# A change to a kernel

A Trainium2 kernel in raw Bass. Each change is traced through the code before it is run; then its result is given, and at the end why.

## The inputs

From the reference program:

~~~python
D_MODEL = 2048
BATCH = 1
SEQ = 256
DEPTH = 1
GRID_W = 64
CTX_LEN = 256
HA = 8
DK_A = 128
DV_A = 128
WK_A = HA * DK_A
WA = HA * DV_A
CHUNK_A = 64
POOL_WINDOWS = (2, 4, 8, 16)
N_POOL = 4
POOL_GW = 256
WB = N_POOL * POOL_GW
HQ = 8
HKV = 2
GQ = HQ // HKV
HD = 128
WC = HQ * HD
WINDOW = 128
BLOCK_Q = 128
ROPE_THETA = 10000.0
N_BRANCH = 3
BRANCH_W = 1024
D_FF = 4 * D_MODEL
N_ADA = 6
LN_EPS = 1e-5
RMS_EPS = 1e-6
ALPHA = (2.0 * DEPTH) ** 0.25
BETA = (8.0 * DEPTH) ** -0.25
COL_AQ = 0
COL_AI = COL_AQ + WK_A
COL_AG = COL_AI + WA
COL_AFF = COL_AG + WA
COL_AFB = COL_AFF + WK_A
COL_B = COL_AFB + WK_A
COL_CQ = COL_B + WB
COL_CK = COL_CQ + WC
COL_CV = COL_CK + HKV * HD
COL_GATE = COL_CV + HKV * HD
N_COLS = COL_GATE + N_BRANCH * D_MODEL
kernel_name = 'hybrid_dit_hgrn2_pool_swa_trunk'
_drawn_inputs = setup_inputs
def setup_inputs(seed: int = 0) -> dict:
    key = jax.random.key(seed)
    ks = jax.random.split(key, 20)
    def nrm(k, shape, s):
        return jax.random.normal(k, shape, jnp.float32) * s
    return {
        'x': nrm(ks[0], (BATCH, SEQ, D_MODEL), 1.0),
        'c': nrm(ks[1], (BATCH, D_MODEL), 1.0),
        'ctx': nrm(ks[2], (BATCH, CTX_LEN, D_MODEL), 1.0),
        'c_ctx': nrm(ks[3], (D_MODEL,), 1.0),
        'w_ada': nrm(ks[4], (DEPTH, D_MODEL, N_ADA * D_MODEL), 0.3 * D_MODEL ** -0.5),
        'b_ada': nrm(ks[5], (DEPTH, N_ADA * D_MODEL), 0.02),
        'w_in': nrm(ks[6], (DEPTH, D_MODEL, N_COLS), D_MODEL ** -0.5),
        'hgrn_lb': nrm(ks[7], (DEPTH, 2, WK_A), 0.1),
        'hgrn_norm': 1.0 + nrm(ks[8], (DEPTH, WA), 0.1),
        'pool_w': nrm(ks[9], (DEPTH, N_POOL, POOL_GW, POOL_GW), POOL_GW ** -0.5),
        'pool_scale': 1.0 + nrm(ks[10], (DEPTH, WB), 0.1),
        'attn_sink': nrm(ks[11], (DEPTH, HQ), 0.5),
        'w_branch': nrm(ks[12], (DEPTH, N_BRANCH, BRANCH_W, D_MODEL), BRANCH_W ** -0.5),
        'w_out': nrm(ks[13], (DEPTH, D_MODEL, D_MODEL), BETA * D_MODEL ** -0.5),
        'ln1_g': 1.0 + nrm(ks[14], (DEPTH, D_MODEL), 0.1),
        'ln1_b': nrm(ks[15], (DEPTH, D_MODEL), 0.02),
        'w_ff1': nrm(ks[16], (DEPTH, D_MODEL, D_FF), D_MODEL ** -0.5),
        'w_ff2': nrm(ks[17], (DEPTH, D_FF, D_MODEL), BETA * D_FF ** -0.5),
        'ln2_g': 1.0 + nrm(ks[18], (DEPTH, D_MODEL), 0.1),
        'ln2_b': nrm(ks[19], (DEPTH, D_MODEL), 0.02),
    }
def setup_inputs(seed=0):
    import zlib
    import numpy as np
    out = dict(_drawn_inputs(seed))
    spreads = {}
    factors = {'ctx': 8.0,
     'c_ctx': 8.0,
     'b_ada': 3.76,
     'hgrn_norm': 23.758,
     'pool_scale': 8.0,
     'attn_sink': 8.0,
     'ln1_b': 2.745,
     'ln2_b': 2.931}
    for name, (base, spread) in spreads.items():
        noise = np.random.default_rng([zlib.crc32(name.encode()), seed]).standard_normal(out[name].shape)
        drawn = base * np.exp(spread * noise) if base else spread * noise
        out[name] = jnp.asarray(drawn.astype(out[name].dtype))
    for name, factor in factors.items():
        out[name] = (out[name] * factor).astype(out[name].dtype)
    return out
~~~

## The kernel

This version passes the check below. Parts that the changes do not touch are left out, as marked.

~~~python
from contextlib import ExitStack
import numpy as np
import concourse.bass as bass
from concourse import mybir
F32 = mybir.dt.float32
F32R = mybir.dt.float32r
U8 = mybir.dt.uint8
ALU = mybir.AluOpType
ACT = mybir.ActivationFunctionType
AX = mybir.AxisListType.X
P = 128
D = 2048
T = 256
C = 256
KT = D // P
PW = 512
CK = 4
HEADS = 8
HD = 128
GRID_W = 64
ALPHA = 2.0 ** 0.25
LN_EPS = 1e-5
RMS_EPS = 1e-6
SCALE = HD ** -0.5
NEG = -1e30
WINDOWS = (2, 4, 8, 16)
LEVELS = (128, 64, 32, 16, 8, 4, 2, 1, 0)
RAW = 4
EXTRA = 4
PAN_AQ, PAN_AI, PAN_AG, PAN_AF, PAN_B, PAN_CQ, PAN_CKV, PAN_GATE = 0, 2, 4, 6, 10, 12, 14, 15
V_C, V_CC, V_BADA, V_NORM, V_PSC, V_L1G, V_L1B, V_SINK, NV = (
    0, 16, 32, 128, 136, 144, 160, 176, 184)
K_ID, K_TRI, K_COS, K_SIN, K_SEL, NK = 0, 128, 384, 640, 896, 898
R_BG1, R_BG2, R_L1G, R_L1B, R_L2G, R_L2B = range(6)
SUMS = (12, 13, 14, 15, 16, 17, 18, 19, 8, 9, 10, 11, 20, 21, 22, 23)
BRANCHES = (0, 2, 1)
class Stream:
    def __init__(self):
        self.order, self.place, self.nth = [], {}, {}
        self.count = {"s": 0, "p": 0, "a": 0}
        self.split_order = []
        self.ring = RAW + EXTRA
        self.slots, self.uses, self.holder = [], [], []
    def add(self, kind, name, n, src, index):
        self.place[name, n] = at = len(self.order)
        slot = at % self.ring
        before = [m for m in range(at) if self.slots[m] == slot]
        self.slots.append(slot)
        self.uses.append(len(before) + 1)
        self.holder.append(before[-1] if before else None)
        self.nth[name, n] = self.count[kind]
        self.count[kind] += 1
        self.order.append((kind, name, n, src, index))
        if kind == "s":
            self.split_order.append((name, n))
    def slot(self, name, n):
        return self.slots[self.place[name, n]]
    def full(self, name, n):
        return 16 * self.uses[self.place[name, n]]
    def half(self, name, n, h):
        return 2 * self.nth[name, n] + h
    def following(self, name, n):
        i = self.nth[name, n] + 1
        return self.split_order[i] if i < len(self.split_order) else None
def stream():
    st = Stream()
    def panel(name, first, n, src, index):
        st.add("s", name, first + n, src, index)
    for kc in range(4):
# ... lines 70 to 73 left out
        for k in range(4):
            if kc == 3 and k == 2:
                panel("vals", 0, 3, "w_in", 4 * PAN_AI + 3)
            st.add("p", "ada", 8 * kc + 4 + k, "w_ada", 16 + 4 * kc + k)
    st.ring = RAW
    done = 0
    def summed():
        nonlocal done
        st.add("a", "sum", done, "w_ada", 4 * SUMS[done // 4] + done % 4)
        done += 1
# ... lines 84 to 115 left out
ST = stream()
class Panels:
    def __init__(self):
        self.used = self.blocks = 0
        self.emptied = {"A": 0, "V": 0}
        self.bank = {}
        self.last, self.base, self.before, self.own = {}, {}, {}, {}
    def add(self, name, first, chunks, banks, who):
        for n in range(first, first + chunks):
            for h in range(2):
                if n == first + chunks - 1 and h == 1:
                    self.base[name, first] = self.blocks
                    self.blocks += len(banks)
                    self.last[ST.half(name, n, h)] = ("blk_done", self.blocks)
                else:
                    self.used += 1
                    self.last[ST.half(name, n, h)] = ("w_used", self.used)
        self.before[name, first] = [self.bank.get(b) for b in banks]
# ... lines 134 to 137 left out
def panels():
# ... lines 139 to 146 left out
    for i in range(2):
        for n, who in enumerate("VAV"):
            pn.add("mix", 12 * i + 4 * n, 4, four, who)
    for j in range(3):
        for pp in range(4):
            pn.add("gates", 24 * j + 6 * pp, 4, (0, 1), "A")
            pn.add("gates", 24 * j + 6 * pp + 4, 2, (2, 3), "V")
    for i in range(4):
        pn.add("out", 4 * i, 4, (0, 1) if i % 2 == 0 else (2, 3), "V")
    for f in range(4):
        for i in range(4):
            pn.add("mlp", 32 * f + 4 * i, 4, four, "V")
        for i in range(4):
            pn.add("mlp", 32 * f + 16 + 4 * i, 4, (0, 1) if i % 2 == 0 else (2, 3), "V")
    return pn
PN = panels()
def build(nc, vecs, cst, rcnt, masks, xT, xtok, rows, w_ada, w_in, pool_w, w_br, w_out, w_f1, w_f2, outT):
    weights_of = {"w_ada": w_ada, "w_in": w_in, "w_br": w_br, "w_out": w_out, "w_f1": w_f1, "w_f2": w_f2}
    with ExitStack() as ctx:
        KB = 1024
        SIZE = 222 * KB + 512
        arena = ctx.enter_context(nc.sbuf_tensor("arena", [P, SIZE // 4], F32))
        base = (nc.sbuf_base - SIZE) // 32 * 32
        def at(name, shape, off, dt=F32):
            return nc.alloc_sbuf_tensor_at(name, shape, dt, offset=base + int(off))
        slots = [at(f"raw{n}", [P, CK, PW], off * KB)
                 for n, off in enumerate((0, 8, 16, 24, 160, 168, 184, 208))]
        whi = at("whi", [P, 4, 2, PW], 32 * KB, F32R)
        wlo = at("wlo", [P, 4, 2, PW], 48 * KB, F32R)
        hCL = at("hCL", [P, KT, 2, C + T], 64 * KB, F32R)
        hC, hL = hCL[:, :, :, 0:C], hCL[:, :, :, C:]
        def ctx_half(name, first, n):
            whole = at(name, [P, n, C + T], 64 * KB + first * 2 * KB)
            return whole[:, :, 0:C]
        q_t = ctx_half("q_t", 0, HEADS)
        ya = ctx_half("ya", 8, HEADS)
        cq = ctx_half("cq", 16, HEADS)
        xb = ctx_half("xb", 24, HEADS)
        pw_sb = ctx_half("pw_sb", 0, 8)
        rc_sb = ctx_half("rc_sb", 8, 4)
        gz = ctx_half("gz", 12, 4)
        g1b = ctx_half("g1b", 16, 8)
        res = at("res", [P, 2, D], 64 * KB)
        acc = at("acc", [P, 2, D], 80 * KB)
        g2b = at("g2b", [P, D], 96 * KB)
        lng = at("lng", [P, D], 112 * KB)
        lnb = at("lnb", [P, D], 120 * KB)
        xin = at("xin", [P, KT, 2, T], 128 * KB)
        lfk = at("lfk", [P, 2 * HEADS, T], 128 * KB)
        lf = at("lf", [P, 2 * HEADS, T], 144 * KB)
# ... lines 197 to 208 left out
        h4 = at("h4", [P, 2, 4, T], 184 * KB)
        am = at("am", [P, 2, PW], 192 * KB)
        ht = at("ht", [P, 2, 2, T], 196 * KB)
        mk_in = at("mk_in", [P, 7, P], 200 * KB)
# ... lines 213 to 248 left out
        main = ctx.enter_context(nc.psum_tensor("main", [P, 4, 512], F32))
        side = ctx.enter_context(nc.psum_tensor("side", [P, 4, 512], F32))
        ADA_PS = 448
        def sem(name):
            return ctx.enter_context(nc.semaphore(name))
        raw_full = [sem(f"raw_full{i}") for i in range(RAW + EXTRA)]
        x_in = [sem(f"x_in{i}") for i in range(4)]
        hi_made, lo_made, ada_used, raw_used = sem("hi_made"), sem("lo_made"), sem("ada_used"), sem("raw_used")
# ... lines 257 to 271 left out
        def head_blocks(t, g, h):
            return t[:, 4 * g:4 * g + 4].rearrange("p e (n a h) -> p (e n) a h", a=2, h=h)
        def level_blocks(t, h):
            return t.rearrange("p e (n a h) -> p (e n) a h", a=2, h=h)
        def keys_of(unit):
            return slice(384, 512) if unit % 2 == 0 else slice(256, 384)
        def heads_of(it, b):
            first = (it % 2) * PW + HD * b
            return slice(first, first + HD)
        def cols(n):
            return slice(PW * n, PW * (n + 1))
        def in_rows(t, n):
            return t[:, 2 * n:2 * n + 2]
        def as_rows(psum):
            return psum.rearrange("p (a b) -> p a b", b=C)
        def spread(n):
            return rows[n:n + 1].to_broadcast([P, D])
        block = ctx.enter_context(nc.Block())
        @block.sync
        def _(sp):
            for n, (kind, name, k, src, index) in enumerate(ST.order):
                if name == "ada" and k % 8 == 4:
                    kt = 4 * (k // 8)
                    sp.dma_start(xin[:, kt:kt + 4].rearrange("p k v t -> p (k v t)"),
                                 xT[:, kt * 2 * T:(kt + 4) * 2 * T]).then_inc(x_in[k // 8], 16)
                if ST.holder[n] is not None:
                    was, old, o, _, _ = ST.order[ST.holder[n]]
                    if was == "p":
                        sp.wait_ge(raw_used, ST.nth[old, o] + 1)
                    elif was == "s":
                        sp.wait_ge(lo_made, ST.half(old, o, 1) + 1)
                    else:
                        sp.wait_ge(ada_used, ST.nth[old, o] + 1)
                slot = ST.slots[n]
                sp.dma_start(slots[slot][:].rearrange("p a b -> p (a b)"),
                             weights_of[src][index]).then_inc(raw_full[slot], 16)
            for n in (1, 3, 5, 7):
                sp.wait_ge(y_out, n + 1)
                sp.dma_start(outT[n // 4, :, cols(n % 4)], res[:, n // 4, cols(n % 4)]).then_inc(stored, 16)
        @block.scalar
        def _(act):
            A = nc.scalar.activation
            drain = nc.scalar.drain
            def split(name, n, halves=(0, 1)):
                slot = ST.slot(name, n)
                act.wait_ge(raw_full[slot], ST.full(name, n))
                for h in halves:
                    q = ST.half(name, n, h)
                    if q >= 4:
                        which, count = PN.last[q - 4]
                        act.wait_ge(ended[which], count)
                    nc.scalar.copy(whi[:, q % 4], slots[slot][:, 2 * h:2 * h + 2]).then_inc(hi_made, 1)
            def split_after(name, n):
                if ST.following(name, n):
                    split(*ST.following(name, n))
            def blk(name, first, b):
                act.wait_ge(blk_done, PN.base[name, first] + b + 1)
            act.dma_start(vv[:], vecs).then_inc(vec_in, 16)
            act.dma_start(cs[:], cst).then_inc(cst_in, 16)
            act.wait_ge(vec_in, 16)
            A(sm[:].rearrange("p v k -> p (v k)"), vv[:, V_C:V_C + 2 * KT], ACT.Sigmoid).then_inc(silu_sig, 1)
            act.wait_ge(silu_in, 1)
            act.wait_ge(cleared, 1)
            nc.scalar.copy(sR[:, :, 0:2], sm[:].rearrange("p v k -> p k v")).then_inc(silu_hi, 1)
            def sums_out(n):
                act.wait_ge(raw_used, 4 * n + 4)
                if n >= 2:
                    act.wait_ge(am_used, n - 1)
                nc.scalar.copy(am[:, n % 2], side[:, 1 + n % 2]).then_inc(am_out, 1)
            def modulated(kc):
                for kt in range(4 * kc, 4 * kc + 4):
                    act.wait_ge(h_tmp, kt + 1)
                    nc.scalar.copy(hCL[:, kt, 0], ht[:, kt % 2].rearrange("p v t -> p (v t)")).then_inc(h_hi, 1)
            act.wait_ge(cst_in, 16)
            sums_out(0)
# ... lines 347 to 356 left out
            for n in range(3, 12):
                split_after("vals", n)
                if n % 4 == 3:
                    t = n // 4
                    for b in range(4):
                        blk("vals", 4 * t, b)
                        if t < 2:
                            dst = (vc, vl)[b // 2][:, b % 2, PW * t:PW * (t + 1)]
                        elif b < 2:
                            dst = ak[:, b]
                        else:
                            dst = av[:, 2 * (b - 2):2 * (b - 1)].rearrange("p a n -> p (a n)")
                        nc.scalar.copy(dst, main[:, b]).then_inc(freed["A"], 1)
            def key_copy(it):
                act.wait_ge(key_tr, it + 1)
                nc.scalar.copy(kcT[:], side[:, 0:2].rearrange("p a b -> p (a b)")).then_inc(key_cp, 1)
            def state_copy(it):
                act.wait_ge(st_ps, it + 1)
                nc.scalar.copy(st[:, 4 * it:4 * it + 4].rearrange("p a b -> p (a b)"), side[:, 2]).then_inc(st_cp, 1)
            def gate_log(it, b):
                L = zLs[b % 2]
                drain()
                A(L[:], z4[:, b], ACT.Abs)
                drain()
                A(L[:], L[:], ACT.Exp, scale=-1.0)
                drain()
                A(L[:], L[:], ACT.Ln, bias=1.0).then_inc(z_log, 1)
            def gate_keys(it, b):
                act.wait_ge(z_arg, it * 4 + b + 1)
                A(kctx[:, b], zLs[b % 2][:, 0:C], ACT.Exp).then_inc(key_in, 1)
            act.wait_ge(cleared, 2)
            nc.scalar.preload_act_table_set("natural_log_exp_and_others")
            for it in range(4):
# ... lines 390 to 402 left out
                for b in range(4):
                    blk("forget", 4 * it, b)
                    nc.scalar.copy(z4[:, b], main[:, b]).then_inc(freed["A"], 1)
            for k in range(8):
                split_after("query", k)
# ... lines 408 to 415 left out
                if k == 3:
                    for b in range(4):
                        blk("query", 0, b)
                        nc.scalar.copy(q_t[:, b], main[:, b, 0:T]).then_inc(freed["A"], 1)
                if k == 5:
                    key_copy(3)
                if k == 6:
                    state_copy(3)
            def inverse_rms(i):
                act.wait_ge(o_ms, i + 1)
                A(o_r[i], side[:, 0:2].rearrange("p a (c b) -> p (a c) b", b=T), ACT.Ln, scale=1.0 / HD, bias=RMS_EPS)
                drain()
                A(o_r[i], o_r[i], ACT.Exp, scale=-0.5).then_inc(o_rs, 1)
            def swap(h):
                g4 = cq[:, 4 * h:4 * h + 4]
                drain()
                nc.scalar.copy(qs[0:64], g4[64:128])
                nc.scalar.copy(qs[64:128], g4[0:64])
                nc.scalar.copy(ks[0:64, 0], ak[64:128, h, C:])
                nc.scalar.copy(ks[64:128, 0], ak[0:64, h, C:]).then_inc(at_sw, 1)
            for i in range(2):
                for k in range(12):
# ... lines 438 to 455 left out
                    if k == 7:
                        for b in range(4):
                            blk("mix", 12 * i + 4, b)
                            nc.scalar.copy(cq[:, i * 4 + b], main[:, b, 0:T]).then_inc(freed["A"], 1)
            act.wait_ge(vg_in, 2)
            swap(0)
            def gate_out(j, pp):
                first = 24 * j + 6 * pp
                for t in range(2):
                    blk("gates", first, t)
                    A(sg[:, t], main[:, t], ACT.Sigmoid).then_inc(freed["A"], 1)
            for h in range(2):
                for k in range(12):
# ... lines 469 to 478 left out
                    if 5 <= k <= 11 and k % 2 == 1:
                        e = (k - 5) // 2
                        act.wait_ge(at_o, h * 4 + e + 1)
                        nc.scalar.copy(cq[:, h * 4 + e], side[:, 3, 0:T]).then_inc(at_y, 1)
                    u = k - 3
                    if 0 <= u < 8:
# ... lines 485 to 505 left out
            for b in range(8):
                act.wait_ge(pool_ps, b // 2 * 2 + 2 if b < 6 else b + 1)
                A(xb[:, b], side[:, (b % 7) // 2, (b % 7) % 2 * T:(b % 7) % 2 * T + T], ACT.Identity,
                  scale=vv[:, V_PSC + b:V_PSC + b + 1]).then_inc(pool_y, 1)
            act.dma_start(ax[:], xtok).then_inc(ax_ld, 16)
            def merged_hi(pp):
                act.wait_ge(m_tr, pp + 1)
                src = side[:, 2 * (pp % 2):2 * (pp % 2) + 2].rearrange("p a (c b) -> p (a c) b", b=T)
                nc.scalar.copy(mR[:, 4 * pp:4 * pp + 4, 0], src).then_inc(m_hi, 1)
            for pp in range(4):
                for k in range(6):
# ... lines 517 to 525 left out
            for n in range(15):
                split_after("out", n)
                if n == 0:
                    act.wait_ge(blk_done, PN.base["gates", 70] + 2)
                    act.dma_start(lng[:], spread(R_L1G)).then_inc(ln_ld, 16)
                    act.dma_start(lnb[:], spread(R_L1B)).then_inc(ln_ld, 16)
                    merged_hi(3)
            def inverse_std(n, t):
                act.wait_ge(var_in, 2 * n + t + 1)
                A(rs[:, t:t + 1], mv[:, t, 1:2], ACT.Ln, bias=LN_EPS)
                drain()
                A(rs[:, t:t + 1], rs[:, t:t + 1], ACT.Exp, scale=-0.5).then_inc(rs_out, 1)
# ... lines 538 to 552 left out
                def affine(out, n):
                    k = 4 * q + n
                    return A(out, src[:, n], ACT.Identity, scale=mods2[:, KT + k:KT + k + 1],
                             bias=mods2[:, k:k + 1])
# ... lines 557 to 585 left out
        def _(pool):
# ... lines 587 to 589 left out
            TT = nc.gpsimd.tensor_tensor
            drain = nc.gpsimd.drain
            def two_parts(out, src, count):
                one = ones[:, 0:1].unsqueeze(2) if len(src.shape) == 3 else ones[:, 0:1]
                one = one.to_broadcast(list(src.shape))
                TT(out[0], src, one, ALU.mult)
                drain()
                TT(out[1], src, out[0].bitcast(F32), ALU.subtract).then_inc(count, 1)
            def level_args(i, k):
                h = LEVELS[k]
# ... lines 600 to 647 left out
            def group_values(h):
                nc.gpsimd.tensor_copy(avg[:], av[:, :, HD * h:HD * (h + 1)]).then_inc(at_v, 1)
# ... lines 650 to 660 left out
            def merge(j, pp):
                for t in range(2):
                    drain()
                    pool.wait_ge(freed["V"], PN.own["gates", 24 * j + 6 * pp + 4] + t + 1)
                    rows_m = m_t[:, t, cols(pp)].rearrange("p (a b) -> p a b", b=C)
                    TT(rows_m, rows_m, gz[:, 2 * t:2 * t + 2], ALU.add).then_inc(m_done, 1)
# ... lines 667 to 694 left out
            def residual_rows(t):
                pool.wait_ge(n_done[t], 4)
                pool.wait_ge(ln_ld, 32)
                TT(ax[:, t], res[:, t], lng[:], ALU.mult)
                drain()
                TT(ax[:, t], ax[:, t], lnb[:], ALU.add).then_inc(x1_done, 1)
            for f in range(4):
                for i in range(4):
                    first = 32 * f + 4 * i
                    for b in range(4):
                        drain()
                        pool.wait_ge(freed["V"], PN.own["mlp", first] + b + 1)
                        TT(sq[:, b], sq[:, b], sq[:, b], ALU.mult)
                        drain()
                        if f and i == 0 and b == 0:
                            pool.wait_ge(blk_done, PN.base["mlp", first - 4] + 2)
                        two_parts([hid[:, i * 4 + b, n] for n in range(2)], sq[:, b], hid_lo)
                if f == 0:
                    for t in range(2):
                        residual_rows(t)
        @block.vector
        def _(dve):
            TT, TS, STT = nc.vector.tensor_tensor, nc.vector.tensor_scalar, nc.vector.scalar_tensor_tensor
            drain = nc.vector.drain
            def split(name, n, halves=(0, 1)):
                slot = ST.slot(name, n)
                for h in halves:
                    q = ST.half(name, n, h)
                    dve.wait_ge(hi_made, q + 1)
                    TT(wlo[:, q % 4], slots[slot][:, 2 * h:2 * h + 2], whi[:, q % 4].bitcast(F32),
                       ALU.subtract).then_inc(lo_made, 1)
            def split_after(name, n):
                if ST.following(name, n):
                    split(*ST.following(name, n))
            def blk(name, first, b):
                dve.wait_ge(blk_done, PN.base[name, first] + b + 1)
            def ada_sum(n):
                slot, k = ST.slot("sum", n), n % 4
                dve.wait_ge(raw_full[slot], ST.full("sum", n))
                if k == 0 and n:
                    dve.wait_ge(asum_ps, n // 4)
                for j in range(CK):
                    s = sm[:, 0, k * CK + j:k * CK + j + 1]
                    if k == 0 and j == 0:
                        last = TS(asum[:], slots[slot][:, j], s, None, ALU.mult)
                    else:
                        drain()
                        last = STT(asum[:], slots[slot][:, j], s, asum[:], ALU.mult, ALU.add)
                last.then_inc(ada_used, 1)
            def gate1_out(n):
                dve.wait_ge(g1_ld, 16)
                dve.wait_ge(asum_ps, 9 + n)
                TT(in_rows(g1b, n), in_rows(g1b, n), as_rows(side[:, 2]), ALU.add).then_inc(bc_used, 1)
            def gate2_out(n):
                dve.wait_ge(g2_ld, 16)
                dve.wait_ge(asum_ps, 13 + n)
                TT(g2b[:, cols(n)], g2b[:, cols(n)], side[:, 2], ALU.add).then_inc(bc_used, 1)
# ... lines 752 to 755 left out
            def mods_out(kc):
                sh, sc = slice(4 * kc, 4 * kc + 4), slice(KT + 4 * kc, KT + 4 * kc + 4)
                dve.wait_ge(am_used, 2 * kc + 2)
                TT(mods1[:, sh], side[:, 0, 8 * kc:8 * kc + 8].rearrange("p (c v) -> p c v", v=2),
                   vv[:, V_BADA + 4 * kc:V_BADA + 4 * kc + 4].unsqueeze(2).to_broadcast([P, 4, 2]), ALU.add)
                STT(mods1[:, sc], side[:, 0, 32 + 8 * kc:40 + 8 * kc].rearrange("p (c v) -> p c v", v=2), 1.0,
                    vv[:, V_BADA + KT + 4 * kc:V_BADA + KT + 4 * kc + 4].unsqueeze(2).to_broadcast([P, 4, 2]),
                    ALU.add, ALU.add)
                drain()
            def modulate(kc):
                dve.wait_ge(x_in[kc], 16)
                def lo(k):
                    dve.wait_ge(h_hi, k + 1)
                    TT(hCL[:, k, 1], ht[:, k % 2].rearrange("p v t -> p (v t)"), hCL[:, k, 0].bitcast(F32),
                       ALU.subtract).then_inc(h_lo, 1)
# ... lines 771 to 834 left out
            def level_operands(i, k):
                t = lv[k % 2]
                dve.wait_ge(lv_exp, i * 9 + k + 1)
                if LEVELS[k]:
                    TT(t[:, 0], t[:, 0], q_t[:, 4 * i:4 * i + 4], ALU.mult).then_inc(lv_op, 1)
                else:
                    TT(t[:, 1], t[:, 0], t[:, 1], ALU.add).then_inc(lv_op, 1)
# ... lines 842 to 854 left out
            def outputs(i):
                dve.wait_ge(o_rs, i + 1)
                TT(o_r[i], o_r[i], side[:, 2:4].rearrange("p a (c b) -> p (a c) b", b=T), ALU.mult)
                drain()
                for e in range(4):
                    last = STT(ya[:, i * 4 + e], o_r[i][:, e], vv[:, i * 4 + (V_NORM + e):i * 4 + (V_NORM + e + 1)],
                               ya[:, i * 4 + e], ALU.mult, ALU.mult)
                last.then_inc(y_done, 1)
# ... lines 863 to 897 left out
            def branch_out(j, pp):
                first = 24 * j + 6 * pp + 4
                for t in range(2):
                    dve.wait_ge(freed["A"], PN.own["gates", first - 4] + t + 1)
                    blk("gates", first, t)
                    if j == 0:
# ... lines 904 to 910 left out
            for h in range(2):
                for k in range(12):
# ... lines 913 to 916 left out
                    if 0 <= u < 8:
# ... lines 918 to 927 left out
                        drain()
                        TS(c[:, 2:3], c[:, 1:2], -1.0, None, ALU.mult).then_inc(at_max, 1)
                        dve.wait_ge(at_exp, h * 8 + u + 1)
                        TT(c[:, 5:6], c[:, 3:4], c[:, 4:5], ALU.add)
                        drain()
                        nc.vector.reciprocal(c[:, 6:7], c[:, 5:6])
                        drain()
                        TS(pr[:, u % 2], pr[:, u % 2], c[:, 6:7], None, ALU.mult).then_inc(at_norm, 1)
                    if k % 6 == 5:
                        branch_out(0, 2 * h + k // 6)
# ... lines 938 to 947 left out
            def merged_lo(pp):
                dve.wait_ge(m_hi, pp + 1)
                src = side[:, 2 * (pp % 2):2 * (pp % 2) + 2].rearrange("p a (c b) -> p (a c) b", b=T)
                TT(mR[:, 4 * pp:4 * pp + 4, 1], src, mR[:, 4 * pp:4 * pp + 4, 0].bitcast(F32),
                   ALU.subtract).then_inc(m_lo, 1)
# ... lines 953 to 964 left out
            def out_rows(i, t):
                blk("out", 4 * i, t)
                out = res[:, t, cols(i)]
                TT(out.rearrange("p (a b) -> p a b", b=C), as_rows(main[:, 2 * (i % 2) + t]), in_rows(g1b, i),
                   ALU.mult).then_inc(freed["V"], 1)
                drain()
                TT(out, out, ax[:, t, cols(i)], ALU.add)
                drain()
                nc.vector.bn_stats(stat[:, t, i], out)
                if i == 3:
                    drain()
                    nc.vector.bn_aggr(mv[:, t], stat[:, t].rearrange("p a b -> p (a b)")).then_inc(var_in, 1)
# ... lines 977 to 984 left out
            def second_rows(q):
                TS(res[:, 1, cols(q)], res[:, 1, cols(q)], mv[:, 1, 0:1], rs[:, 1:2],
                   ALU.subtract, ALU.mult).then_inc(n_done[1], 1)
# ... lines 988 to 1010 left out
            def hidden_out(f, i):
                first = 32 * f + 4 * i
                for b in range(4):
                    if 16 * f + 4 * i + b >= 4:
                        dve.wait_ge(hid_lo, 16 * f + 4 * i + b - 3)
                    blk("mlp", first, b)
                    nc.vector.tensor_scalar_max(sq[:, b], main[:, b, 0:T], 0.0).then_inc(freed["V"], 1)
# ... lines 1018 to 1034 left out
            def last_rows(t):
                dve.wait_ge(rs_out, 3 + t)
                for q in range(4):
                    out = res[:, t, cols(q)]
                    drain()
                    STT(out, out, mv[:, t, 0:1], lng[:, cols(q)], ALU.subtract, ALU.mult)
                    drain()
                    STT(out, out, rs[:, t:t + 1], lnb[:, cols(q)], ALU.mult, ALU.add).then_inc(y_out, 1)
            def residual(t, i):
                drain()
                TT(acc[:, t, cols(i)], acc[:, t, cols(i)], g2b[:, cols(i)], ALU.mult)
                drain()
                STT(ax[:, t, cols(i)], ax[:, t, cols(i)], ALPHA, acc[:, t, cols(i)], ALU.mult, ALU.add)
# ... lines 1048 to 1067 left out
                        elif 32 * f + n < 127:
                            for t in range(2):
                                ff_out(f, n // 4 - 4, t)
                    if f == 3 and n == 17:
                        dve.wait_ge(x1_done, 2)
                    if f == 3 and 17 <= n < 25:
                        residual((n - 17) % 2, (n - 17) // 2)
            dve.wait_ge(ln_ld, 64)
            for t in range(2):
                ff_out(3, 3, t)
                last_rows(t)
        @block.tensor
        def _(pe):
            mm = nc.tensor.matmul
            def bank(name, first, b):
                need = PN.before[name, first][b]
                if need:
                    pe.wait_ge(freed[need[0]], need[1])
            def half_ready(name, n, h):
                q = ST.half(name, n, h)
                pe.wait_ge(lo_made, q + 1)
                return q % 4
            def three(out, w_hi, w_lo, x_hi, x_lo, start, stop):
                mm(out, w_hi, x_hi, start=start, stop=False)
                mm(out, w_hi, x_lo, start=False, stop=False)
                return mm(out, w_lo, x_hi, start=False, stop=stop)
            def features(name, first, x, lo, hi, ready=None, between=lambda k: None, middle=lambda k: None):
                for n in range(4):
                    for h in range(2):
                        if ready is not None:
                            ready(n, h)
                        par = half_ready(name, first + n, h)
                        for b in range(4):
                            if n == 0 and h == 0:
                                bank(name, first, b)
                            for j in range(2):
                                kt = 4 * n + 2 * h + j
                                w_hi, w_lo = (w[:, par, j, P * b:P * (b + 1)] for w in (whi, wlo))
                                last = three(main[:, b, 0:hi - lo], w_hi, w_lo, x[:, kt, 0, lo:hi], x[:, kt, 1, lo:hi],
                                             kt == 0, kt == 15)
                            if n == 3 and h == 1:
                                last.then_inc(blk_done, 1)
                        if n < 3 or h == 0:
                            last.then_inc(w_used, 1)
                        if h == 0:
                            middle(n)
                    between(n)
            def tokens(name, first, chunks, banks, x, ready=None, between=lambda k: None, apart=0):
                def half(n, h, t):
                    par = half_ready(name, first + n, h)
                    if n == 0 and h == 0:
                        bank(name, first, t)
                    for j in range(2):
                        kt = 4 * n + 2 * h + j
                        start, stop = kt == 0, kt == 4 * chunks - 1
                        own = slice(P * t, P * (t + 1))
                        out = main[:, banks + t]
                        mm(out, x[:, kt, 0, own], whi[:, par, j], start=start, stop=False)
                        mm(out, x[:, kt, 0, own], wlo[:, par, j], start=False, stop=False)
                        last = mm(out, x[:, kt, 1, own], whi[:, par, j], start=False, stop=stop)
                    end = n == chunks - 1 and h == 1
                    if end:
                        last.then_inc(blk_done, 1)
                    elif t == 1:
                        last.then_inc(w_used, 1)
                for n in range(chunks - apart):
                    if ready is not None:
                        ready(n)
                    for h in range(2):
                        for t in range(2):
                            half(n, h, t)
                    between(n)
                for t in range(2):
                    for n in range(chunks - apart, chunks):
                        if ready is not None and t == 0:
                            ready(n)
                        for h in range(2):
                            half(n, h, t)
            def ada_chunk(n):
                p, k = n // 4, n % 4
                slot = ST.slot("ada", n)
                pe.wait_ge(raw_full[slot], ST.full("ada", n))
                if k == 0 and p >= 2:
                    pe.wait_ge(am_out, p - 1)
                for j in range(CK):
                    group = slice(32 * j, 32 * j + 32)
                    last = mm(side[group, 1 + p % 2], sR[:, k * CK + j], slots[slot][:, j], start=k == 0, stop=k == 3,
                              tile_position=(0, 32 * j), skip_group_check=True)
                last.then_inc(raw_used, 1)
            def turn(p):
                pe.wait_ge(am_out, p + 1)
                first = 32 * (p % 2) + 8 * (p // 2)
                for b in range(4):
                    last = mm(side[:, 0, first + 2 * b:first + 2 * b + 2], am[:, p % 2, P * b:P * (b + 1)],
                              cs[:, K_SEL:K_SEL + 2], start=True, stop=True)
                last.then_inc(am_used, 1)
# ... lines 1164 to 1176 left out
            def inputs_ready(n, h):
                pe.wait_ge(h_lo, 4 * n + 2 * h + 2)
# ... lines 1179 to 1201 left out
            def ada_turn(n):
                pe.wait_ge(ada_used, n * 4 + 4)
                for b in range(4):
                    at_col = ADA_PS + 4 * n + b
                    last = mm(side[:, 3, at_col:at_col + 1], asum[:, P * b:P * (b + 1)], ones[:, 0:1],
                              start=True, stop=True)
                last.then_inc(asum_ps, 1)
            def ada_spread(n):
                pe.wait_ge(ada_used, n * 4 + 4)
                if n > 8:
                    pe.wait_ge(bc_used, n - 8)
                mm(side[:, 2], ones[:], asum[:], start=True, stop=True).then_inc(asum_ps, 1)
# ... lines 1214 to 1251 left out
            def keys_turned(it):
                pe.wait_ge(key_in, it * 4 + 4)
                for n in range(8):
                    last = nc.tensor.transpose(side[:, n // 4, P * (n % 4):P * (n % 4 + 1)],
                                               kctx[:, n // 2, P * (n % 2):P * (n % 2 + 1)], cs[:, K_ID:K_ID + P])
                last.then_inc(key_tr, 1)
            def states(it):
                pe.wait_ge(key_cp, it + 1)
                for b in range(4):
                    for tile in range(2):
                        last = mm(side[:, 2, HD * b:HD * (b + 1)], kcT[:, C * b + P * tile:C * b + P * (tile + 1)],
                                  vc[:, tile, heads_of(it, b)], start=tile == 0, stop=tile == 1)
                last.then_inc(st_ps, 1)
            for it in range(4):
                def between(k):
                    if k == 0:
                        if it:
                            ada_turn(3 + it)
                        if it >= 2:
                            states(it - 2)
                    if k == 3 and it:
                        keys_turned(it - 1)
                features("forget", 4 * it, hCL, 0, C + T, between=between,
                         middle=lambda k: ada_turn(3) if it == k == 0 else None)
            def query(k):
                if k == 0:
                    ada_turn(7)
                    states(2)
                if k == 4:
                    keys_turned(3)
                if k == 5:
                    states(3)
# ... lines 1284 to 1299 left out
            def outputs(i):
                pe.wait_ge(lv_cp, i * 9 + 9)
                pe.wait_ge(o_op, i + 1)
                pe.wait_ge(vg_in, i + 1)
                for e in range(4):
                    out = side[:, 2 + e // 2, T * (e % 2):T * (e % 2 + 1)]
                    own = slice(HD * e, HD * (e + 1))
                    mm(out, vg[:, 0, own], pT[:, 0, e], start=True, stop=False)
                    mm(out, vg[:, 1, own], pT[:, 1, e], start=False, stop=False)
                    mm(out, sg_st[:, 0, own], lv[0][:, 0, e], start=False, stop=False)
                    last = mm(out, sg_st[:, 1, own], lv[0][:, 1, e], start=False, stop=True)
                last.then_inc(o_ps, 1)
            for i in range(2):
                def beside(k):
                    if 1 <= k < 10:
                        level(i, k - 1)
                    if k == 10:
                        outputs(i)
                    if k == 11:
                        pe.wait_ge(o_sq, i + 1)
                        for n in range(2):
                            last = mm(side[:, n], ones[:], o_s[i][:, 2 * n:2 * n + 2], start=True, stop=True)
                        last.then_inc(o_ms, 1)
                for n in range(3):
                    features("mix", 12 * i + 4 * n, hCL, C, C + T, between=lambda k, n=n: beside(4 * n + k))
            def branch(j, pp, between):
                first = 24 * j + 6 * pp
                tokens("gates", first, 4, 0, hL, between=between)
                tokens("gates", first + 4, 2, 2, yR[j % 2], ready=lambda k: pe.wait_ge(y_lo, j + 1),
                       between=lambda k: between(4 + k))
            for h in range(2):
# ... lines 1331 to 1360 left out
                for p in range(2):
                    branch(0, 2 * h + p, lambda k, p=p: attend(6 * p + k))
            for pp in range(4):
                def spread_gate(k):
                    if k == 4 and pp % 2:
                        pe.wait_ge(at_y, 8)
                        ada_spread(8 + pp // 2)
# ... lines 1368 to 1370 left out
            for b in range(8):
# ... lines 1372 to 1377 left out
                last.then_inc(pool_ps, 1)
            def merged(pp):
                pe.wait_ge(m_done, 8 + 2 * pp + 2)
                if pp >= 2:
                    pe.wait_ge(m_lo, pp - 1)
                if pp % 2:
                    pe.wait_ge(bc_used, 3 + pp // 2)
                if pp == 0:
                    pe.wait_ge(pool_y, 8)
                for f in range(4):
                    for t in range(2):
                        out = side[:, 2 * (pp % 2) + f // 2, T * (f % 2) + P * t:T * (f % 2) + P * (t + 1)]
                        last = nc.tensor.transpose(out, m_t[:, t, PW * pp + P * f:PW * pp + P * (f + 1)],
                                                   cs[:, K_ID:K_ID + P])
                last.then_inc(m_tr, 1)
            for pp in range(4):
                def beside_last(k):
                    if k == 2 and pp:
                        merged(pp - 1)
                    if k == 4 and pp % 2:
                        pe.wait_ge(pool_y, 8)
                        if pp == 3:
                            pe.wait_ge(m_lo, 2)
                        ada_spread(10 + pp // 2)
                branch(2, pp, beside_last)
            for i in range(4):
                tokens("out", 4 * i, 4, 2 * (i % 2), mR, ready=lambda k: pe.wait_ge(m_lo, k + 1),
                       between=lambda k: merged(3) if i == 0 and k == 0 else None, apart=2 if i == 3 else 0)
            def normalized(q, t):
                if q >= 2 and t == 0:
                    pe.wait_ge(h2_lo, 2 * q - 2)
                pe.wait_ge(n_done[t], q + 1)
                for f in range(4):
                    out = side[:, 2 * (q % 2) + f // 2, T * (f % 2) + P * t:T * (f % 2) + P * (t + 1)]
                    last = nc.tensor.transpose(out, res[:, t, PW * q + P * f:PW * q + P * (f + 1)],
                                               cs[:, K_ID:K_ID + P])
                if t == 1:
                    last.then_inc(h2_tr, 1)
            normalized(0, 0)
            normalized(1, 0)
            normalized(0, 1)
            normalized(1, 1)
            for f in range(4):
                for i in range(4):
                    def after(k):
                        if f == 0 and i == 0 and k < 2:
                            normalized(2 + k, 0)
                            normalized(2 + k, 1)
                    features("mlp", 32 * f + 4 * i, h2, 0, T, ready=lambda k, h: pe.wait_ge(h2_lo, 2 * k + h + 1),
                             between=after)
                for i in range(4):
                    tokens("mlp", 32 * f + 16 + 4 * i, 4, 2 * (i % 2), hid,
                           ready=lambda k: pe.wait_ge(hid_lo, 16 * f + 4 * k + 4),
                           between=lambda k: ada_spread(12 + f) if i == 0 and k == 0 else None,
                           apart=2 if f == i == 3 else 0)
def constants():
    cst = np.zeros((P, NK), np.float32)
    cst[:, K_ID:K_ID + P] = np.eye(P)
    q, k = np.arange(P)[:, None], np.arange(P)[None, :]
    cst[:, K_TRI:K_TRI + P] = np.where(k <= q, 0.0, NEG)
    cst[:, K_TRI + P:K_TRI + 2 * P] = np.where(k >= q, 0.0, NEG)
    freq = (10000.0 ** (-np.arange(HD // 4, dtype=np.float32) / (HD // 4))).astype(np.float32)
    t = np.arange(T)
    ang = np.concatenate([(t // GRID_W).astype(np.float32)[:, None] * freq,
                          (t % GRID_W).astype(np.float32)[:, None] * freq], -1).T
    cst[:, K_COS:K_COS + T] = np.concatenate([np.cos(ang)] * 2)
    cst[:, K_SIN:K_SIN + T] = np.concatenate([-np.sin(ang), np.sin(ang)])
    for group in range(4):
        cst[32 * group:32 * group + 2, K_SEL:K_SEL + 2] = np.eye(2)
    rcnt = np.zeros((P, 4, T), np.float32)
    for n, w in enumerate(WINDOWS):
        rcnt[:, n] = 1.0 / (np.clip(t + w // 2, 0, T) - np.clip(t - w // 2, 0, T))
    masks = np.zeros((P, 7, P), np.float32)
    for n, size in enumerate((64, 32, 16, 8, 4, 2, 1)):
        masks[:, n] = q // size == k // size
    return cst, rcnt, masks.reshape(P, 7 * P)
def chunks(w):
    K, N = w.shape
    w = w.reshape(K // (CK * P), CK, P, N // PW, PW).transpose(3, 0, 2, 1, 4)
    return np.ascontiguousarray(w).reshape(-1, P, CK * PW)
def columns(v):
    return v.reshape(-1, P).T
def kernel(**inputs):
    import concourse.bacc as bacc
# ... lines 1462 to 1484 left out
    args = [nc.dram_tensor(k, v.shape, mybir.dt.from_np(v.dtype), kind="ExternalInput").ap()
            for k, v in arrays.items()]
    args.append(nc.dram_tensor("out_0", (2, P, D), F32, kind="ExternalOutput").ap())
# ... lines 1488 to 1492 left out
~~~

## The check

Each version is built for the chip and then run in the instruction-level simulator with its race detector on. The run must end, and the outputs must be finite and agree with the reference within bounds. A version can fail by a data race, a semaphore race, a deadlock, NaN or inf, wrong values, a read of memory that it has not written, or a refusal by the build. The simulator fills memory that was never written with NaN and refuses most reads of bytes that still belong to an earlier tile.

## Change 1, to the kernel above

~~~diff
--- before.py
+++ after.py
@@ -25,8 +25,9 @@
 NEG = -1e30
 WINDOWS = (2, 4, 8, 16)
 LEVELS = (128, 64, 32, 16, 8, 4, 2, 1, 0)
-RAW = 4
-EXTRA = 4
+RAW = 5
+HALVES = 3
+EXTRA = 3
 PAN_AQ, PAN_AI, PAN_AG, PAN_AF, PAN_B, PAN_CQ, PAN_CKV, PAN_GATE = 0, 2, 4, 6, 10, 12, 14, 15
 V_C, V_CC, V_BADA, V_NORM, V_PSC, V_L1G, V_L1B, V_SINK, NV = (
     0, 16, 32, 128, 136, 144, 160, 176, 184)
@@ -170,9 +171,9 @@
         def at(name, shape, off, dt=F32):
             return nc.alloc_sbuf_tensor_at(name, shape, dt, offset=base + int(off))
         slots = [at(f"raw{n}", [P, CK, PW], off * KB)
-                 for n, off in enumerate((0, 8, 16, 24, 160, 168, 184, 208))]
-        whi = at("whi", [P, 4, 2, PW], 32 * KB, F32R)
-        wlo = at("wlo", [P, 4, 2, PW], 48 * KB, F32R)
+                 for n, off in enumerate((0, 8, 16, 24, 32, 160, 168, 184))]
+        whi = at("whi", [P, HALVES, 2, PW], 40 * KB, F32R)
+        wlo = at("wlo", [P, HALVES, 2, PW], 52 * KB, F32R)
         hCL = at("hCL", [P, KT, 2, C + T], 64 * KB, F32R)
         hC, hL = hCL[:, :, :, 0:C], hCL[:, :, :, C:]
         def ctx_half(name, first, n):
@@ -317,10 +318,10 @@
                 act.wait_ge(raw_full[slot], ST.full(name, n))
                 for h in halves:
                     q = ST.half(name, n, h)
-                    if q >= 4:
-                        which, count = PN.last[q - 4]
+                    if q >= HALVES:
+                        which, count = PN.last[q - HALVES]
                         act.wait_ge(ended[which], count)
-                    nc.scalar.copy(whi[:, q % 4], slots[slot][:, 2 * h:2 * h + 2]).then_inc(hi_made, 1)
+                    nc.scalar.copy(whi[:, q % HALVES], slots[slot][:, 2 * h:2 * h + 2]).then_inc(hi_made, 1)
             def split_after(name, n):
                 if ST.following(name, n):
                     split(*ST.following(name, n))
@@ -721,7 +722,7 @@
                 for h in halves:
                     q = ST.half(name, n, h)
                     dve.wait_ge(hi_made, q + 1)
-                    TT(wlo[:, q % 4], slots[slot][:, 2 * h:2 * h + 2], whi[:, q % 4].bitcast(F32),
+                    TT(wlo[:, q % HALVES], slots[slot][:, 2 * h:2 * h + 2], whi[:, q % HALVES].bitcast(F32),
                        ALU.subtract).then_inc(lo_made, 1)
             def split_after(name, n):
                 if ST.following(name, n):
@@ -1086,7 +1087,7 @@
             def half_ready(name, n, h):
                 q = ST.half(name, n, h)
                 pe.wait_ge(lo_made, q + 1)
-                return q % 4
+                return q % HALVES
             def three(out, w_hi, w_lo, x_hi, x_lo, start, stop):
                 mm(out, w_hi, x_hi, start=start, stop=False)
                 mm(out, w_hi, x_lo, start=False, stop=False)
@@ -1402,7 +1403,7 @@
                 branch(2, pp, beside_last)
             for i in range(4):
                 tokens("out", 4 * i, 4, 2 * (i % 2), mR, ready=lambda k: pe.wait_ge(m_lo, k + 1),
-                       between=lambda k: merged(3) if i == 0 and k == 0 else None, apart=2 if i == 3 else 0)
+                       between=lambda k: merged(3) if i == 0 and k == 0 else None, apart=1 if i == 3 else 0)
             def normalized(q, t):
                 if q >= 2 and t == 0:
                     pe.wait_ge(h2_lo, 2 * q - 2)
@@ -1429,7 +1430,7 @@
                     tokens("mlp", 32 * f + 16 + 4 * i, 4, 2 * (i % 2), hid,
                            ready=lambda k: pe.wait_ge(hid_lo, 16 * f + 4 * k + 4),
                            between=lambda k: ada_spread(12 + f) if i == 0 and k == 0 else None,
-                           apart=2 if f == i == 3 else 0)
+                           apart=1 if f == i == 3 else 0)
 def constants():
     cst = np.zeros((P, NK), np.float32)
     cst[:, K_ID:K_ID + P] = np.eye(P)
~~~

### Trace

1. Hunks in order.
 - Constants: `RAW` 4→5, `EXTRA` 4→3, new `HALVES = 3`. These touch `Stream.ring`, `ST.slots`, `ST.holder` and the number of `raw_full` semaphores.
 - Allocation: raw slots now at 0, 8, 16, 24, 32, 160, 168, 184 KB; `whi` at 40 KB and `wlo` at 52 KB, three halves each.
 - ACT `split`: the wait moves to `PN.last[q - HALVES]`, the index to `q % HALVES`.
 - DVE `split`: the same index.
 - PE `half_ready`: returns `q % HALVES`.
 - `tokens("out", ...)` and the last `tokens("mlp", ...)`: `apart` 2→1.

2. Space. A raw slot is CK*PW*4 = 8 KB, so five of them fill 0..40 KB. `whi` is 3*2*512*4 = 12 KB, 40..52. `wlo` is 12 KB, 52..64. `hCL` starts at 64 KB. The regions abut without overlap, and the arena size is unchanged. The offsets tuple has 8 entries, and `raw_full` has RAW + EXTRA = 8. The first ring is also 8, so no index runs past the list.

3. Do 160, 168 and 184 clash with anything new? All three were raw slots already; only the panels in them move by one position. Old slot 4 (160) becomes new slot 5, and old slot 6 (184) becomes new slot 7. 208 KB is simply vacated. The named neighbour `xin` spans 128..160 and `am` starts at 192, so neither is touched. `h4` at 184..192 overlapped the old slot as well, but now overlaps a panel one position later. Its writer is in left-out lines. A tensor filled from `main` after `blk("vals", 0, b)` follows PE's last matmul of vals panels 0 to 3 into block b. PE had waited on `lo_made`, which DVE raises after its own read of the slot. That closes the split panels for such a writer.

4. Ring change. `slot = at % self.ring` uses 8 at first, then `st.ring = RAW` makes it 5. Can a slot be refilled early where the modulus changes? `before` is every earlier position with the same slot, and `holder` is the last of them, whatever the modulus. If the first phase had 36 entries (partly left out), position 36 gets slot 1 with holder 33, 37 slot 2 with holder 34, 38 slot 3 with holder 35, 39 slot 4 with holder 28, and 40 slot 0 with holder 32. SP waits on `raw_used`, `lo_made` or `ada_used` by the holder's kind. `lo_made` for half 1 follows both DVE reads, and each DVE read follows `hi_made`, so ACT has read too. `full` counts uses per slot, so the `raw_full` totals hold. Later the distance is 5 instead of 4, which is looser.

5. Reuse of halves. First trips: q=0,1,2 take buffers 0,1,2 without a wait. q=3 takes buffer 0 and waits on `PN.last[0]`, normally `("w_used", 1)`, PE's completion on half 0. q=4 takes buffer 1 after half 1. A middle trip, panel n+1: q=2n+2 waits for 2n-1, and q=2n+3 waits for 2n. DVE writes `wlo` only after `hi_made` q+1, which lies behind the same wait, so both buffers are protected. The three engines agree on modulus 3. The hi copy of q also follows PE's use of q-3, hence DVE's read of `whi` for q-3, through `lo_made`. No race is found on these buffers.

6. `tokens` with `apart`. For t=0 it runs the last `apart` chunks, then again for t=1, so 2*apart halves stay live. The old value 2 needs four halves, which would stall with three. The new value 1 needs two. In out i=3, panels 12, 13 and 14 run normally, then (15,h0,t0), (15,h1,t0), (15,h0,t1), (15,h1,t1). Panel 15 half 1 is split after panel 14 half 0, which is finished in the ordinary loop. The `w_used` order stays h0 before the ending `blk_done`, matching `Panels.add`. The final mlp unit is the same.

7. The new, stricter wait: ACT's `split_after(n)` now needs half 0 of panel n consumed, where the old one needed only panel n-1. DVE inherits this through `hi_made`. Question: does PE, before half 0 of panel n, wait for ACT or DVE work placed after `split_after(n)`?
 - vals: drains at `n % 4 == 3`, following the split of panel n+1. That split needs panel n half 0, and its bank was freed one unit earlier. Closed.
 - query: `key_copy(3)` at k=5; `states(3)` waits on it in `query(5)`, after panel 5. Closed. `keys_turned(3)` sits at k=4; `gate_keys` placement is left out.
 - mix: drains of the middle unit at k==7, immediately after that unit. Closed.
 - gates: `branch_out` at k%6==5; banks 2,3 are wanted again only at chunk 4 of the next unit. Closed.
 - attention: `at_y` copies at odd k from 5; `attend` is partly left out, so its exact waits cannot be matched.

8. out and mlp. At n=0 ACT runs `split_after("out", 0)`, then `merged_hi(3)`. That split needs out 0 half 0, whose ready is `m_lo` 1, not 4. PE runs `merged(3)` in between(0), and only `ready(3)` needs `m_lo` 4. The cycle does not form on the ACT side; where DVE calls `merged_lo(3)` is left out. For mlp, `ready(3)` of tokens i=0 needs `hid_lo` 16f+16. The printed `ff_out(f, n//4 - 4, t)` and the final call after the loop fit drains at every fourth panel's end, and the split ahead of such a drain needs only that panel's half 0.

9. The two places that remain. At startup, split of vals 1 half 1 (q=3) now needs vals 0 half 0, which needs `inputs_ready(0, 0)`, `h_lo` 2, hence `modulated(0)`. Before the mlp, splitting mlp 1 half 1 now needs mlp 0 half 0, hence `h2_lo` 1. If ACT splits either panel fully before that work, there is a deadlock. Both ACT sequences are in left-out lines, so this stays open.

10. Operands. Shapes of the copies and subtractions stay [P, 2, PW], dtypes stay F32 and F32R, and matmuls still read SBUF and write PSUM. The smaller `apart` only delays t=0's `blk_done` relative to t=1. `out_rows` waits on it by count. The PSUM banks `banks + t` do not change.

11. Weighing. Storage, ring bookkeeping, buffer reuse and the `apart` reduction hold in the printed lines. The riskiest new access is the `whi[:, q % HALVES]` overwrite, closed by `act.wait_ge(ended[which], count)` with `PN.last[q - HALVES]`. The residual danger is a deadlock from lost split lookahead at startup or before the mlp. The printed schedule consistently puts work no later than its own panel index, which fits three halves. The forecast is a pass, with deadlock as the alternative.

Verdict before the run: it passes the check (chance of passing: 66 in 100).

### Result

The version passed the check. It also gave the right result on a Trainium2 chip.

## Why change 1 passed

A near version deadlocked:

~~~text
DeadlockException: Deadlock detected!
simulate(): machine quiescent with 45 timeline(s) still parked — deadlock:
  core 0 I-13020: parked on SemWait { wait: SyncWait { sync_type: semaphore, id: 113, ant_name: Some("lo_made"), wait_mode: sem_ge_imm, wait_value: Some(296), wait_reg: None }, receive_overhead_ns: 29 }
  core 0 I-1303
~~~

From that version to this one:

~~~diff
--- before.py
+++ after.py
@@ -1404,5 +1404,5 @@
             for i in range(4):
                 tokens("out", 4 * i, 4, 2 * (i % 2), mR, ready=lambda k: pe.wait_ge(m_lo, k + 1),
-                       between=lambda k: merged(3) if i == 0 and k == 0 else None, apart=2 if i == 3 else 0)
+                       between=lambda k: merged(3) if i == 0 and k == 0 else None, apart=1 if i == 3 else 0)
             def normalized(q, t):
                 if q >= 2 and t == 0:
@@ -1431,5 +1431,5 @@
                            ready=lambda k: pe.wait_ge(hid_lo, 16 * f + 4 * k + 4),
                            between=lambda k: ada_spread(12 + f) if i == 0 and k == 0 else None,
-                           apart=2 if f == i == 3 else 0)
+                           apart=1 if f == i == 3 else 0)
 def constants():
     cst = np.zeros((P, NK), np.float32)
~~~

The easiest place to break is the tail of `tokens`, where t=0 runs over the last `apart` chunks before t=1 revisits them. Only t=1 issues `last.then_inc(w_used, 1)`, so 2*`apart` halves must be live at once, against `HALVES = 3`. With `apart=1` the unit `out` i=3 holds two, so it fits.

The near version differs only in `apart=2`, which needs four. The split panels before `mlp` number 12+16+8+24+72+16 = 148. `out` 15 is therefore nth 147, with halves 294 and 295. PE at t=0 reaches 295 and `pe.wait_ge(lo_made, q + 1)` becomes 296, the value in the message. ACT may split 295 only after `PN.last[292]`, the `w_used` of `out` 14 half 0. PE issues that at t=1, behind the parked wait. DVE's increment follows `hi_made`, so the cycle is closed. The part of the message shown names only the `lo_made` wait; the ACT side follows from the code.

The last `mlp` unit has the same shape and the same remedy; its own hang was not run, since `out` parks first. The former four buffers exactly held four halves. The rule comes from the code, and the message confirms it. This version passed the check and was right on the chip.

The trace in hindsight. The forecast was right. Step 6 decided it: "The old value 2 needs four halves, which would stall with three", and it pairs half 1 of panel 15 with half 0 of panel 14, which are halves 295 and 292. Step 5 supplies the reuse distance.

Step 3 guessed how `h4` is written, step 4 supposed 36 entries in the first ring, and steps 7 to 9 met left-out lines. The pass settles, for this schedule, the open doubts about `attend`, `merged_lo(3)`, the startup split of `vals` 1 and the split of `mlp` 1.

To carry over. When a ring of shared buffers shrinks, count how many entries each consumer order holds before its first release; a loop that revisits the last chunks per output tile holds all of them, and must fit the new depth.
